# A change to a kernel

A Trainium2 kernel in Tile for eight cores. Each change is traced through the code before it is run; then its result is given, and at the end why.

## The inputs

From the reference program:

~~~python
D_MODEL = 1024
BATCH = 1
SEQ = 2048
DEPTH = 1
N_MIXERS = 2
HEAD_DIM = 64
MIX_WIDTH = 3 * D_MODEL // 4
MEM_WIDTH = D_MODEL - MIX_WIDTH
MEM_HEADS = 4
MEM_HEAD_DIM = MEM_WIDTH // MEM_HEADS
MEM_TOKENS = 256
RWKV_HEADS = MIX_WIDTH // HEAD_DIM
DECAY_LORA = 64
ICLR_LORA = 64
GATE_LORA = 128
RWKV_COLS = 3 * MIX_WIDTH + DECAY_LORA + ICLR_LORA + GATE_LORA
RWKV_IN = RWKV_COLS + MEM_WIDTH
DIFF_HEADS = MIX_WIDTH // (2 * HEAD_DIM)
DIFF_IN = 3 * MIX_WIDTH + MEM_WIDTH
D_FF = 4 * D_MODEL
N_RWKV_LAYERS = (DEPTH + N_MIXERS - 1) // N_MIXERS
N_DIFF_LAYERS = DEPTH // N_MIXERS
Q_BLOCK = 128
RMS_EPS = 1e-6
GN_EPS = 64e-5
kernel_name = "rwkv7_diffattn_alibi_memxattn_hybrid"
~~~

The reference program's inputs, by name, type and shape, before any split over the cores:

~~~text
x: bfloat16 [1, 2048, 1024]
mem: bfloat16 [1, 256, 1024]
norm_mix_g: bfloat16 [1, 1024]
norm_ffn_g: bfloat16 [1, 1024]
w_out: bfloat16 [1, 1024, 1024]
w_ff1: bfloat16 [1, 1024, 4096]
w_ff2: bfloat16 [1, 4096, 1024]
mem_norm_g: bfloat16 [1024]
w_mem_kv: bfloat16 [1024, 512]
mem_q_norm_g: bfloat16 [1, 64]
mem_k_norm_g: bfloat16 [1, 64]
rw_in: bfloat16 [1, 1024, 2816]
rw_mu: bfloat16 [1, 2560]
rw_w0: bfloat16 [1, 768]
rw_w2: bfloat16 [1, 64, 768]
rw_a0: bfloat16 [1, 768]
rw_a2: bfloat16 [1, 64, 768]
rw_g2: bfloat16 [1, 128, 768]
rw_k_k: bfloat16 [1, 768]
rw_k_a: bfloat16 [1, 768]
rw_r_k: bfloat16 [1, 12, 64]
rw_lnx_g: bfloat16 [1, 768]
rw_lnx_b: bfloat16 [1, 768]
df_in: bfloat16 [0, 1024, 2560]
df_q_norm_g: bfloat16 [0, 2, 64]
df_k_norm_g: bfloat16 [0, 2, 64]
df_lq1: bfloat16 [0, 64]
df_lk1: bfloat16 [0, 64]
df_lq2: bfloat16 [0, 64]
df_lk2: bfloat16 [0, 64]
df_subln_g: bfloat16 [0, 128]
~~~

## The kernel

This version passes the check below. Parts that the changes do not touch are left out, as marked.

~~~python
import numpy as np
import ml_dtypes
import concourse.bass as bass
from concourse import mybir
BF = mybir.dt.bfloat16
F32 = mybir.dt.float32
A = mybir.AluOpType
AF = mybir.ActivationFunctionType
AX = mybir.AxisListType
P = 128
CW = float(np.exp(-0.5))
GROUPS = [list(range(8))]
def input_shard_spec():
    return {}
def _const_table():
    p = np.arange(128)
    q = p % 64
    c64 = np.arange(64)
    cols = []
    pos = {}
    def add(name, arr):
        pos[name] = (sum(a.shape[1] for a in cols), arr.shape[1])
        cols.append(arr.astype(np.float32))
# ... lines 24 to 34 left out
    def lev(m):
        return ((q[:, None] // m) % 2 == 1) & ((c64[None, :] // m) == (q[:, None] // m) - 1)
# ... lines 37 to 47 left out
class _Program:
    def __init__(self, ap_type):
        self.ap_type = ap_type
        self.ops = []
        self.mem = {}
        self.spans = {}
        self.last = None
        self.banks = {}
        self.touch = {}
    def span(self, ap):
# ... lines 58 to 70 left out
        return self.spans[key]
    def add(self, eng, fn, outs, reads, cost, lat=0.0, dma=0, after=(), bonus=0.0, behind=(), mode=None):
        o = _Op()
        o.eng, o.cost, o.lat, o.dma, o.bonus, o.mode, o.succs = eng, cost, lat, dma, bonus, mode, []
        i = len(self.ops)
        preds = {}
        if eng == "PE" and self.last == (i - 1, outs[0].tensor.name) and self.ops[-1].mode == mode and self.ops[-1].cost + cost < 0.45:
            o = self.ops[-1]
            i -= 1
            preds = o.preds
            o.fn, o.cost = o.fn + [fn], o.cost + cost
        else:
            self.ops.append(o)
            o.fn, o.preds = [fn], preds
        self.last = (i, outs[0].tensor.name) if eng == "PE" else None
        def edge(j, raw):
            if j == i:
                return
            p = self.ops[j]
            if p.eng == eng and not p.dma and not p.lat:
                d = 0.13 if raw and eng != "PE" else 0.0
            elif p.eng == "PE":
                d = 0.2
            else:
                d = 0.155
            preds[j] = max(preds.get(j, 0.0), d)
        for aps, w in ((reads, False), (outs, True)):
            for ap in aps:
                if str(ap.space) == "DRAM":
                    continue
                h, b = self.span(ap)
                log = self.mem.setdefault(ap.tensor.name, [])
                keep = []
                for ent in log:
                    j, eh, eb, ew = ent
                    if (eh & h) and (eb & b) and j != i:
                        if w or ew:
                            edge(j, ew and not w)
                        if w and (eh | h) == h and (b == -1 or (eb | b) == b):
                            continue
                    keep.append(ent)
                keep.append((i, h, b, w))
                if ap.tensor.name in self.banks:
                    self.touch.setdefault(ap.tensor.name, []).append(i)
                self.mem[ap.tensor.name] = keep
        for j in after:
            edge(j, False)
        for j in behind:
            preds.setdefault(j, -1.0)
        return i
    def prepare(self):
        ops = self.ops
        for i, o in enumerate(ops):
            for j in o.preds:
                ops[j].succs.append(i)
        for i in range(len(ops) - 1, -1, -1):
            o = ops[i]
            o.pri = max([ops[q].pri + max(ops[q].preds[i], 0.0) for q in o.succs], default=0.0) + o.cost + o.lat
# ... lines 129 to 216 left out
    def gaps(self, order, t_min, margin):
        start = {i: t for t, i in order}
        uses = {}
        for name, ids in self.touch.items():
            ev = sorted((start[i], i) for i in set(ids))
            uses[name] = ([t for t, _ in ev], [i for _, i in ev])
        end = 0.0
        out = {}
        for t, i in order:
# ... lines 226 to 229 left out
            if t > t_min and n > 0:
                for name, (ts, ids) in uses.items():
                    k = int(np.searchsorted(ts, t - 1e-6))
                    if 0 < k < len(ids):
                        p, q = self.ops[ids[k - 1]], self.ops[ids[k]]
                        if p.eng != "PE" and q.eng == "PE" and ts[k - 1] + p.cost + margin < end:
                            out[i] = (name, min(n, 30))
                            break
            end = max(end, t + o.cost)
        return out
class _Engine:
    def __init__(self, prog, name, real):
        self.prog, self.name, self.real = prog, name, real
    def __getattr__(self, m):
        prog, name, real = self.prog, self.name, getattr(self.real, m)
        def call(*args, after=(), bonus=0.0, behind=(), **kw):
            vals = list(args) + list(kw.values())
            aps = [v for v in vals if isinstance(v, prog.ap_type)]
            fn = lambda: real(*args, **kw)
            if not aps:
                return prog.add(name, fn, [], [], 1.3, after=after, bonus=bonus)
            out = kw["out"] if "out" in kw else aps[0]
            outs = [out] + ([kw["accum_out"]] if kw.get("accum_out") is not None else [])
# ... lines 253 to 259 left out
            if m == "dma_start":
                return prog.add(name, fn, outs, reads, 0.45 if name == "Pool" else 0.38, dma=nb, after=after, bonus=bonus, behind=behind)
            for r in reads:
                k = 1
# ... lines 264 to 274 left out
            elif name == "ACT":
                cost = 0.06 + n * 0.00083 + (0.09 if len(reads) > 1 else 0.0) + (0.09 if len(outs) > 1 else 0.0)
            elif name == "Pool":
                cost = 0.13 + n * 0.0019
            elif m == "tensor_tensor_scan":
# ... lines 280 to 284 left out
            mode = (reads[0].shape[0] > 64, out.shape[0] > 64) if name == "PE" else None
            return prog.add(name, fn, outs, reads, cost, after=after, bonus=bonus, mode=mode)
        return call
class _Recorder:
    def __init__(self, prog, nc):
        self.tensor = _Engine(prog, "PE", nc.tensor)
        self.vector = _Engine(prog, "DVE", nc.vector)
        self.scalar = _Engine(prog, "ACT", nc.scalar)
        self.gpsimd = _Engine(prog, "Pool", nc.gpsimd)
        self.sync = _Engine(prog, "SP", nc.sync)
def kernel(tc, ins, outs):
    nc = tc.nc
    out = outs[0]
    TOK = 256
    NCH = 4
    NG = 3
    HS = (slice(0, 64), slice(64, 128))
    tab, pos = _const_table()
    tab_d = nc.inline_tensor(tab, name="ctab")
    flag_np = np.ones((8, 128), np.float32)
    flag_np[0, :] = 0.0
    flag_d = nc.inline_tensor(flag_np, name="cflag")
    cst_p = tc.sbuf_pool(name="cst", bufs=1)
    wts_p = tc.sbuf_pool(name="wts", bufs=1)
    ps_p = tc.psum_pool(name="ps", bufs=1)
    cst, wts, psp = cst_p.__enter__(), wts_p.__enter__(), ps_p.__enter__()
    grp_p = tc.sbuf_pool(name="grp", bufs=1)
    grp = grp_p.__enter__()
    pid_sp = nc.sync.partition_id()
    pid_v = nc.vector.partition_id()
    PB = {"z": 2, "c2": 1, "c3": 1, "x": 1, "c0": 1, "c1": 1, "m": 1}
    bank = {(t, i): psp.tile([P, 512], F32, name="bank_%s%d" % (t, i)) for t, n in PB.items() for i in range(n)}
    prog = _Program(type(bank["m", 0]))
    prog.banks = {b.tensor.name: b for b in bank.values()}
    R = _Recorder(prog, nc)
    turn = {}
    def view(flat, shape, dt):
        n = 1
        for d in shape[1:]:
            n *= d
        if flat.dtype != dt:
            flat = flat.bitcast(dt)
        ap = flat[0:shape[0], 0:n]
        if len(shape) > 2:
            ax = "abcd"[:len(shape) - 1]
            ap = ap.rearrange("p (%s) -> p %s" % (" ".join(ax), " ".join(ax)), **{a: d for a, d in zip(ax, shape[1:])})
        return ap
    def rotate(tag, n):
        i = turn.get(tag, 0)
        turn[tag] = i + 1
        return i % n
    def ps(shape, dt=F32, name="ps", tag="m"):
        return view(bank[tag, rotate("ps" + tag, PB[tag])], shape, dt)
    SHARE = {}
    for names, tag, n in (
        ("sw lnk lny", "f2", 2), ("rbm", "rbm", 1),
        ("xsq memt memT whi", "t4", 4), ("ev", "ev", 2), ("k", "k", 2), ("r", "r", 2), ("v", "v", 3),
        ("pr pT lnm xh wpr", "t2", 3),
        ("kr y", "kr", 2), ("sq ysq sqm rn rry", "sq", 3), ("g", "g", 1),
    ):
        for nm in names.split():
            SHARE[nm] = (tag, n)
    own = {}
    def G(name, shape, dt=BF, bufs=2, at=None):
        tag, bufs = SHARE.get(name, (name, bufs))
        i = rotate(tag, bufs) if at is None else at
        if (tag, i) not in own:
            n = mybir.dt.size(dt)
            for d in shape[1:]:
                n *= d
            own[tag, i] = grp.tile([P, 2064 if tag == "t4" else n // 2], BF, name="%s_%d" % (tag, i))
        return view(own[tag, i], shape, dt)
    def W(name, at, shape):
        if ("w", at) not in own:
            own["w", at] = wts.tile([P, 2048], BF, name="w_%d" % at)
        return view(own["w", at], shape, BF)
    pre = {}
    def act(stage, *args, **kw):
        return R.scalar.activation(*args, after=() if stage is None else (pre[stage],), **kw)
    x_in = ins["x"][0]
    pre["ln0"] = R.scalar.preload_act_table_set("natural_log_exp_and_others")
    xt = [cst.tile([P, 1024], BF, name="x%d" % a) for a in range(2)]
    xh = G("xh", (2, 1024))
    first = []
    R.vector.memset(xh[:], 0.0)
    ct = cst.tile([P, tab.shape[1]], BF, name="ct")
    R.scalar.dma_start(out=ct[:], in_=tab_d[:, :])
    for a in range(2):
        R.sync.dma_start(out=xt[a][:], in_=x_in[bass.ds(pid_sp * TOK + a * 128, 128), :], bonus=1e4)
    xblk = x_in.rearrange("(b p) d -> b p d", p=128)
    R.sync.dma_start(out=xh[0:1, :], in_=xblk[bass.ds((pid_sp * 2 + 15) % 16, 1), 127, :])
    def C(name):
        o, n = pos[name]
        return ct[:, o:o + n]
    ident = C("ident")
    i2 = C("i2")
    vpos = {}
    vt = [cst.tile([P, 128], BF, name="vt%d" % i) for i in range(2)]
# ... lines 383 to 385 left out
    def vload(i, name, ap, n, eng):
        vpos[name] = (i, nrow[i])
        j = eng.dma_start(out=vt[i][nrow[i]:nrow[i] + n, :], in_=ap, bonus=5e3)
        if i == 0:
            first.append(j)
        nrow[i] += n
    r128 = lambda ap: ap.rearrange("(j p) -> j p", p=128)
    vload(0, "gmix", r128(ins["norm_mix_g"][0]), 8, R.sync)
    vload(0, "mu", r128(ins["rw_mu"][0]), 20, R.sync)
    vload(0, "w0", r128(ins["rw_w0"][0]), 6, R.sync)
    vload(0, "a0", r128(ins["rw_a0"][0]), 6, R.sync)
    vload(0, "kk", r128(ins["rw_k_k"][0]), 6, R.sync)
    vload(0, "ka", r128(ins["rw_k_a"][0]), 6, R.sync)
    fl = cst.tile([P, 1], F32, name="fl")
    R.sync.dma_start(out=fl[:], in_=flag_d[bass.ds(pid_sp, 1), :].rearrange("a p -> p a"))
    vload(1, "rk", ins["rw_r_k"][0].rearrange("(j two) d -> j (two d)", two=2), 6, R.gpsimd)
    vload(1, "lg", r128(ins["rw_lnx_g"][0]), 6, R.gpsimd)
    vload(1, "lb", r128(ins["rw_lnx_b"][0]), 6, R.gpsimd)
    vload(1, "gffn", r128(ins["norm_ffn_g"][0]), 8, R.gpsimd)
    vload(1, "gmem", r128(ins["mem_norm_g"]), 8, R.gpsimd)
    for m, src in (("mq", "mem_q_norm_g"), ("mk", "mem_k_norm_g")):
        vpos[m] = (1, nrow[1])
        for hh in range(2):
            R.gpsimd.dma_start(out=vt[1][nrow[1]:nrow[1] + 1, hh * 64:hh * 64 + 64], in_=ins[src][0:1, :])
        nrow[1] += 1
    rw = ins["rw_in"][0].rearrange("(k p) c -> p k c", p=128)
    rwt = {}
    SLOT = {9: 0, 3: 1, 0: 2, 6: 3, 10: 4, 4: 6, 1: 7, 7: 0, 5: 1, 2: 2, 8: 3}
    def load_rw(g):
        t = W("rw", SLOT[g], [P, 8, 256])
        R.sync.dma_start(out=t[:], in_=rw[:, :, g * 256:g * 256 + 256], bonus=2e3 if g == 9 else 0.0, behind=first)
        rwt[g] = t
    load_rw(9)
    w2t = cst.tile([P, 768], BF, name="w2a2")
    R.sync.dma_start(out=w2t[0:64, :], in_=ins["rw_w2"][0], bonus=1e3, behind=first)
    R.sync.dma_start(out=w2t[64:128, :], in_=ins["rw_a2"][0], bonus=1e3, behind=first)
    g2t = cst.tile([P, 768], BF, name="g2")
    for g in (3, 0, 6):
        load_rw(g)
    load_rw(10)
    wkv = ins["w_mem_kv"].rearrange("(k p) c -> p k c", p=128)
    wkvt = []
    def load_kv(g):
        t = W("wkv", (5, 6)[g], [P, 8, 256])
        R.sync.dma_start(out=t[:], in_=wkv[:, :, g * 256:g * 256 + 256], behind=first)
        wkvt.append(t)
    load_kv(0)
    for g in (4, 1):
        load_rw(g)
    memt = G("memt", (P, 2, 1024), at=0)
    R.sync.dma_start(out=memt[:], in_=ins["mem"][0].rearrange("(a p) d -> p a d", p=128), behind=first)
    R.sync.dma_start(out=g2t[:], in_=ins["rw_g2"][0], behind=first)
    wov = ins["w_out"][0].rearrange("(g b p) c -> g p b c", b=2, p=128)
    wot = [None] * 4
    def load_wo(g):
        t = W("wo", (0, 1, 2, 7)[g], [P, 2, 1024])
        R.sync.dma_start(out=t[:], in_=wov[g])
        wot[g] = t
    vec = [None, None]
    def load_vec(i):
        pv = ps([P, nrow[i]], BF, name="pv", tag="z")
        R.tensor.transpose(pv[:], vt[i][0:nrow[i], :], ident[0:nrow[i], 0:nrow[i]])
        v = cst.tile([P, nrow[i]], F32, name="vec%d" % i)
        R.vector.tensor_copy(v[:], pv[:])
        vec[i] = v
    def Vr(name, n):
        i, c = vpos[name]
        return vec[i][:, c:c + n]
    def V(name, j):
        i, c = vpos[name]
        return vec[i][:, c + j:c + j + 1]
    eps = cst.tile([P, 3], F32, name="eps")
    R.gpsimd.memset(eps[:, 0:1], 1e-6)
    R.gpsimd.memset(eps[:, 1:2], 64e-5)
    R.gpsimd.memset(eps[:, 2:3], float(15.0 * np.log(2.0)))
    rz = cst.tile([P, 512], BF, name="rz")
    R.gpsimd.tensor_copy(rz[:].rearrange("p (a b) -> p a b", a=8), C("reset")[:, None, :].to_broadcast([P, 8, 64]))
    wz = cst.tile([P, 256], BF, name="wz")
    R.vector.memset(wz[:], 0.0)
    def warm(n):
        pw_ = ps([P, 256], name="pwarm", tag="x")
        for i in range(2 * n):
            R.tensor.matmul(pw_[:], lhsT=wz[:, 0:128], rhs=wz[:], start=True, stop=True)
    def transpose_raw(dst, src, eng):
        rows = src.shape[0]
        pt = ps([P, 8, rows], BF, name="ptr", tag="z")
        for k in range(8):
            R.tensor.transpose(pt[:, k, :], src[:, k * 128:k * 128 + 128], ident[0:rows, 0:rows])
        if eng is nc.scalar:
            R.scalar.copy(dst, pt[:])
        else:
            R.vector.tensor_copy(dst, pt[:])
    def rstd_bcast(rb, src, n, stage):
        sq = G("xsq", (P, 8, n), at=0)
        R.vector.tensor_tensor(sq[:], src, src, A.mult)
        pm = ps([P, n], name="pms", tag="z")
        for k in range(8):
            R.tensor.matmul(pm[:], lhsT=C("ones"), rhs=sq[:, k, :], start=(k == 0), stop=(k == 7))
        act(stage, rb, pm[:], AF.Ln, bias=eps[:, 0:1], scale=1.0 / 1024)
        return act(stage, rb, rb, AF.Exp, scale=-0.5)
    xT = cst.tile([P, 8, 258], BF, name="xT")
    hT = cst.tile([P, 8, 258], BF, name="hT")
    rb = cst.tile([P, 258], F32, name="rb")
# ... lines 489 to 491 left out
    xhT = cst.tile([P, 8, 2], BF, name="xhT")
    transpose_raw(xhT[:], xh[:], nc.vector)
    R.gpsimd.tensor_copy(xT[:, :, 1:2], xhT[:, :, 0:1])
    sqx = G("xsq", (P, 8, 258), at=1)
    pm = ps([P, 257], name="pms", tag="z")
    for sl in (slice(130, 258), slice(1, 130)):
        R.vector.tensor_tensor(sqx[:, :, sl], xT[:, :, sl], xT[:, :, sl], A.mult)
    for sl in (slice(130, 258), slice(1, 130)):
        for k in range(8):
            R.tensor.matmul(pm[:, sl.start - 1:sl.stop - 1], lhsT=C("ones"), rhs=sqx[:, k, sl], start=(k == 0), stop=(k == 7))
    act("ln0", rb[:, 1:258], pm[:], AF.Ln, bias=eps[:, 0:1], scale=1.0 / 1024)
    last_exp = act("ln0", rb[:, 1:258], rb[:, 1:258], AF.Exp, scale=-0.5)
    warm(6)
    load_vec(0)
    oka = cst.tile([P, 6], F32, name="oka")
    R.vector.tensor_scalar(oka[:], Vr("ka", 6), -1.0, 1.0, A.mult, A.add)
    omu = cst.tile([P, 20], F32, name="omu")
    R.vector.tensor_scalar(omu[:], Vr("mu", 20), -1.0, 1.0, A.mult, A.add)
    R.vector.tensor_tensor(rb[:, 1:2], rb[:, 1:2], fl[:], A.mult)
    for k in range(8):
        R.vector.scalar_tensor_tensor(hT[:, k, 1:258], xT[:, k, 1:258], V("gmix", k), rb[:, 1:258], A.mult, A.mult)
    def split_weights(w, gname, at):
        hi = G("whi", (P, 8, 256), at=at)
        for k4 in range(4):
            pr = G("wpr", (P, 2, 256), F32)
            ks = slice(k4 * 2, k4 * 2 + 2)
            R.gpsimd.tensor_tensor(pr[:], w[:, ks, :], Vr(gname, 8)[:, ks][:, :, None].to_broadcast([P, 2, 256]), A.mult)
            R.scalar.copy(hi[:, ks, :], pr[:])
            R.gpsimd.tensor_tensor(w[:, ks, :], pr[:], hi[:, ks, :], A.subtract)
        return hi, w
    def proj(ctile, dst, tag="z"):
        pz = ps([P, 257], name="pz", tag=tag)
        w = rwt[ctile // 2]
        o = (ctile % 2) * 128
        for k in range(8):
            R.tensor.matmul(pz[:], lhsT=w[:, k, o:o + 128], rhs=hT[:, k, 1:258], start=(k == 0), stop=(k == 7))
        tmp = G("sh", (P, TOK), bufs=3)
        act(None, tmp[:], pz[:, 0:TOK], AF.Copy, scale=V("mu", ctile))
        R.vector.scalar_tensor_tensor(dst, pz[:, 1:257], omu[:, ctile:ctile + 1], tmp[:], A.mult, A.add)
    lo = cst.tile([P, 2, TOK], BF, name="lora")
    for i in range(2):
        proj(18 + i, lo[:, i, :])
    load_rw(7)
    f8 = lambda t: t[:].rearrange("p j (c t) -> p (j c) t", c=NCH)
    f1 = lambda t: t[:].rearrange("p a b -> p (a b)")
    SH = (P, 2, TOK)
    SU = (P, 8, 64)
    D = [dict() for _ in range(NG)]
    def projs(g):
        k_, r_, v_ = G("k", SH), G("r", SH), G("v", SH)
        tags = ("z", "c0", "z", "c1", "m", "z") if g == 0 else ("z", "c2", "z", "c3", "m", "z") if g == 1 else ("z", "z", "z", "z", "z", "z")
        for n, dst in enumerate((k_, r_, v_)):
            for i in range(2):
                proj((6, 0, 12)[n] + 2 * g + i, dst[:, i, :], tags[2 * n + i])
        D[g].update(k=k_, r=r_, v=v_)
    projs(0)
    for g in (5, 2, 8):
        load_rw(g)
    pre["sig"] = R.scalar.preload_act_table_set("sigmoid_and_others", after=(last_exp,))
    sigs = []
    sigs.append(act("sig", lo[0:64, 0, :], lo[0:64, 0, :], AF.Tanh))
    css, as_ = [], []
    for g in range(NG):
        pw = ps([P, 2, TOK], name="pw", tag=("c0", "c1", "c2")[g])
        pw2 = ps([P, 2, TOK], name="pw2", tag=("c3", "m", "x")[g])
        for pp, h, vn in ((pw, HS[0], "w0"), (pw2, HS[1], "a0")):
            row = vpos[vn][1] + 2 * g
            R.tensor.matmul(pp[:], lhsT=vt[0][:], rhs=ident[:, row:row + 2][:, :, None].to_broadcast([P, 2, TOK]), start=True, stop=False)
            for i in range(2):
                j = 2 * g + i
                R.tensor.matmul(pp[:, i, :], lhsT=w2t[h, j * 128:j * 128 + 128], rhs=lo[h, 0, :], start=False, stop=(i == 1))
        sw = G("sw", (P, 2, TOK), F32)
        a_ = G("a", (P, 2, TOK), bufs=3)
        sigs.append(act("sig", sw[:], pw[:], AF.Sigmoid))
        sigs.append(act("sig", a_[:], pw2[:], AF.Sigmoid))
        cs = G("cs", (P, 2, TOK), F32, bufs=3)
        R.vector.tensor_tensor_scan(cs[:].rearrange("p a b -> p (a b)"), rz[:], sw[:].rearrange("p a b -> p (a b)"), 0.0, A.mult, A.add)
        css.append(cs)
        as_.append(a_)
    sigs.append(act("sig", lo[:, 1, :], lo[:, 1, :], AF.Sigmoid))
    pre["ln1"] = R.scalar.preload_act_table_set("natural_log_exp_and_others", after=sigs)
    def prep(g):
        d = D[g]
        k_, r_, v_ = d["k"], d["r"], d["v"]
        cs, a_ = css[g], as_[g]
        Ew = G("Ew", (P, 8, 66))
        R.gpsimd.memset(Ew[:, :, 0:2], 1.0)
        act("ln1", Ew[:, :, 2:66], f8(cs), AF.Exp, scale=-CW)
        Ei = G("Ei", SU)
        act("ln1", Ei[:], f8(cs), AF.Exp, scale=CW)
        kr = G("kr", SH)
        for i in range(2):
            R.vector.tensor_scalar(kr[:, i, :], k_[:, i, :], V("kk", 2 * g + i), None, A.mult)
        sq = G("sq", SH)
        R.vector.tensor_tensor(sq[:], kr[:], kr[:], A.mult)
        pss = ps([P, 512], name="pss", tag="z")
        R.tensor.matmul(pss[:], lhsT=C("bones"), rhs=f1(sq), start=True, stop=True)
        lnk = G("lnk", (P, 512), F32)
        R.vector.tensor_scalar(lnk[:], pss[:], 1e-24, float(2.0 ** 30), A.max, A.mult)
        act("ln1", lnk[:], lnk[:], AF.Ln)
        rn = G("rn", SH)
        pre["mema"] = act("ln1", f1(rn), lnk[:], AF.Exp, scale=-0.5, bias=eps[:, 2:3])
        kk = kr
        R.vector.tensor_tensor(kk[:], kr[:], rn[:], A.mult)
        AR = G("AR", (P, 8, 2, 64), bufs=3)
        R.vector.tensor_tensor(AR[:, :, 0, :], f8(kk), Ew[:, :, 1:65], A.mult)
        Bt = G("Bt", SU, bufs=3)
        kka = Bt[:].rearrange("p (j c) t -> p j (c t)", j=2)
        R.vector.tensor_tensor(kka, kk[:], a_[:], A.mult)
        R.vector.tensor_tensor(Bt[:], Bt[:], Ei[:], A.mult)
        R.vector.tensor_tensor(AR[:, :, 1, :], f8(r_), Ew[:, :, 2:66], A.mult)
        for i in range(2):
            j = 2 * g + i
            R.vector.tensor_scalar(a_[:, i, :], a_[:, i, :], V("ka", j), oka[:, j:j + 1], A.mult, A.add)
        kp = k_
        R.vector.tensor_tensor(kp[:], k_[:], a_[:], A.mult)
        Kt = G("Kt", SU, bufs=3)
        R.vector.tensor_tensor(Kt[:], f8(kp), Ei[:], A.mult)
        wc = G("wc", (P, 8), F32)
        R.gpsimd.tensor_copy(wc[:], Ew[:, :, 65])
        dW = G("dW", SU, bufs=3)
        R.gpsimd.tensor_tensor(dW[:], i2[:, None, :].to_broadcast([P, 8, 64]), wc[:, :, None].to_broadcast([P, 8, 64]), A.mult)
        rk = G("rkp", SH)
        pre["memp"] = R.gpsimd.tensor_tensor(rk[:], r_[:], kp[:], A.mult)
        d.update(AR=AR, Bt=Bt, Kt=Kt, dW=dW, rk=rk)
    ml = C("mlev").rearrange("p (a b) -> p a b", a=5)
    def scan(g):
# ... lines 619 to 640 left out
            pt = ps([P, 4, 2, 64], name="pt", tag="c%d" % ((2 * g + jj) % 4))
# ... lines 642 to 659 left out
        DD, XI = [], []
        for jj in range(2):
# ... lines 662 to 666 left out
            xi = G("xi%d" % ((2 * g + jj) % 4), (P, 4, 64), bufs=1)
            R.gpsimd.tensor_tensor(xi[:], X3s[jj][:, :, 0, :], i2[:, None, :].to_broadcast([P, 4, 64]), A.add)
            XI.append(xi)
        for l in range(5):
            for jj in range(2):
# ... lines 672 to 677 left out
                F = G("F%d" % ck, (P, 4, 64), bufs=1)
                R.vector.tensor_tensor(F[:], pf[:], ml[:, l][:, None, :].to_broadcast([P, 4, 64]), A.mult)
                pd = ps([P, 4, 2, 64], name="pd", tag="c%d" % ck)
                dd = G("dd%d" % ck, (P, 4, 2, 64), bufs=2)
# ... lines 682 to 686 left out
                if l < 4:
                    R.scalar.copy(dd[:], pd[:])
                else:
                    act(None, dd[:, :, 1, :], pd[:, :, 1, :], AF.Copy, scale=-1.0)
                DD[jj] = dd
        Rg, PT = G("Rg", SU, bufs=3), G("PT", SU)
        for jj in range(2):
# ... lines 694 to 697 left out
            U = G("U%d" % ((2 * g + jj) % 4), (P, 4, 2, 64), bufs=1)
            pre["mem"] = R.scalar.copy(U[:].rearrange("p a b c -> p a (b c)"), pu[:])
            UU.append(U)
            prp = ps([P, 2, 4, 64], name="prp", tag="c%d" % ((2 * g + jj) % 4))
            for i in range(4):
                u = 4 * jj + i
                for h in HS:
                    R.tensor.matmul(prp[h, 1, i, :], lhsT=U[h, i, 1, :], rhs=TMs[jj][h, i, 3, :], start=True, stop=True)
                    R.tensor.matmul(prp[h, 0, i, :], lhsT=U[h, i, 1, :], rhs=X3s[jj][h, i, 2, :], start=True, stop=True)
            R.vector.tensor_tensor(PT[:, 4 * jj:4 * jj + 4, :], prp[:, 1], dW[:, 4 * jj:4 * jj + 4, :], A.add)
            R.vector.tensor_tensor(Rg[:, 4 * jj:4 * jj + 4, :], prp[:, 0], AR[:, 4 * jj:4 * jj + 4, 1, :], A.add)
        E = G("E", (P, 3, 2, 2, 64))
        mine = G("mine", (P, 2, 2, 64))
        for c in range(4):
            pe = ps([P, 2, 128], name="pe", tag="c%d" % (2 * g % 4))
            for jj in range(2):
                u = 4 * jj + c
                TM, U = TMs[jj], UU[jj]
# ... lines 716 to 731 left out
            else:
                R.scalar.copy(dst, pe[:])
        d.update(mine=mine, E=E, Rg=Rg, X3s=X3s, RKs=RKs, TMs=TMs, UU=UU)
    def exchange(g):
        d = D[g]
        mine = d["mine"]
        ev = G("ev", (P, 8, 256), bufs=3)
        def send():
            with tc.collective(replica_groups=GROUPS, shared_outs=[ev[:]], sems=1) as cc:
                (recv,) = cc.sems
                cc.remote_dma_broadcast_einops(ev[:], mine[:].rearrange("p a b c -> p (a b c)"), remote_sem=recv, repeat="R p f -> S p R f")
                cc.wait_inc(recv, 16, acquire=[ev[:]])
        prog.add("Pool", send, [ev[:]], [mine[:]], 0.06, lat=4.9)
        d["ev"] = ev
    def gate(g):
        d = D[g]
        g_, gl, bvg = G("g", SH), G("gl", SH, bufs=3), G("bvg", SH, bufs=3)
        pgt = ps([P, 2, TOK], name="pgt")
        for i in range(2):
            j = 2 * g + i
            R.tensor.matmul(pgt[:, i, :], lhsT=g2t[:, j * 128:j * 128 + 128], rhs=lo[:, 1, :], start=True, stop=True)
        R.scalar.copy(g_[:], pgt[:])
        for i in range(2):
            act(None, gl[:, i, :], pgt[:, i, :], AF.Copy, scale=V("lg", 2 * g + i))
        pb = ps([P, 2, TOK], name="pb")
        for i in range(2):
            R.tensor.matmul(pb[:, i, :], lhsT=rkb[:, 2 * g + i, :], rhs=d["rk"][:, i, :], start=True, stop=True)
        R.vector.tensor_tensor(bvg[:], pb[:], d["v"][:], A.mult)
        for i in range(2):
            R.vector.scalar_tensor_tensor(bvg[:, i, :], bvg[:, i, :], V("lb", 2 * g + i), g_[:, i, :], A.add, A.mult)
        d.update(gl=gl, bvg=bvg)
    def local_out(g):
        d = D[g]
        E, Rg = d["E"], d["Rg"]
        Gm = G("Gm", (P, 2, 3, 64), bufs=3)
        tag = "c1" if g == 2 else "m"
        pg = ps([P, 2, 3, 64], name="pg", tag=tag)
        for jj in range(2):
            for c in range(1, 4):
                for h in HS:
                    R.tensor.matmul(pg[h, jj, c - 1, :], lhsT=E[h, c - 1, jj, 1, :], rhs=Rg[h, 4 * jj + c, :], start=True, stop=True)
        R.scalar.copy(Gm[:], pg[:])
        Yl = G("Yl", SU, bufs=3)
        for jj in range(2):
            py = ps([P, 4, 64], name="py", tag=tag)
            for c in range(4):
                u = 4 * jj + c
                for h in HS:
                    R.tensor.matmul(py[h, c, :], lhsT=d["UU"][jj][h, c, 0, :], rhs=d["X3s"][jj][h, c, 2, :], start=True, stop=False)
                    if c:
                        R.tensor.matmul(py[h, c, :], lhsT=E[h, c - 1, jj, 0, :], rhs=Rg[h, u, :], start=False, stop=False)
                    R.tensor.matmul(py[h, c, :], lhsT=d["TMs"][jj][h, c, 2, :], rhs=d["RKs"][jj][h, c, 1, :], start=False, stop=True)
            R.scalar.copy(Yl[:, 4 * jj:4 * jj + 4, :], py[:])
        d.update(Gm=Gm, Yl=Yl)
    mix = cst.tile([P, 8, TOK], BF, name="mix")
    def chain(g):
        d = D[g]
        ev = d["ev"]
        Xall = G("Xall", (P, 8, 128), bufs=1)
        R.gpsimd.memset(Xall[:, 0, :], 0.0)
        pxs = ps([P, 4, 2, 64], name="px", tag=("x", "c2", "c0")[g])
        for t in range(7):
            e = ev[:, t, :].rearrange("p (j b k) -> p j b k", j=2, b=2)
            dst = Xall[:, t + 1, :].rearrange("p (j k) -> p j k", j=2)
            if t == 0:
                R.vector.tensor_copy(dst, e[:, :, 0, :])
                continue
            px = pxs[:, t % 4]
            for jj in range(2):
                for h in HS:
                    R.tensor.matmul(px[h, jj, :], lhsT=e[h, jj, 1, :], rhs=Xall[h, t, jj * 64:jj * 64 + 64], start=True, stop=True)
            R.vector.tensor_tensor(dst, px[:], e[:, :, 0, :], A.add)
        xin = G("xin", (P, 128))
        R.vector.tensor_copy(xin[:], Xall[:, bass.ds(pid_v, 1), :].rearrange("p a b -> p (a b)"))
        py = ps([P, 2, 4, 64], name="pyx", tag=("x", "c3", "c1")[g])
        yf = py[:].rearrange("p a b c -> p (a b c)")
        R.tensor.matmul(yf, lhsT=ident, rhs=f1(d["Yl"]), start=True, stop=False)
        for jj in range(2):
            for h in HS:
                R.tensor.matmul(py[h, jj, 0, :], lhsT=xin[h, jj * 64:jj * 64 + 64], rhs=d["Rg"][h, 4 * jj, :], start=False, stop=False)
                R.tensor.matmul(py[h, jj, 1:4, :], lhsT=xin[h, jj * 64:jj * 64 + 64], rhs=d["Gm"][h, jj, :, :], start=False, stop=(jj == 1))
        sq = G("ysq", (P, 512))
        R.scalar.activation(sq[:], yf, AF.Square)
        y = G("y", (P, 512))
        R.vector.tensor_tensor(y[:], yf, f1(d["gl"]), A.mult)
        pvr = ps([P, 512], name="pvr", tag=("z", "c2", "c0")[g])
        R.tensor.matmul(pvr[:], lhsT=C("bones"), rhs=sq[:], start=True, stop=True)
        ln = G("lny", (P, 512), F32)
        act("ln1", ln[:], pvr[:], AF.Ln, bias=eps[:, 1:2], scale=1.0 / 64)
        rr = G("rry", (P, 512))
        act("ln1", rr[:], ln[:], AF.Exp, scale=-0.5)
        R.vector.tensor_tensor(y[:], y[:], rr[:], A.mult)
        R.vector.tensor_tensor(mix[:, 2 * g:2 * g + 2, :].rearrange("p a b -> p (a b)"), y[:], f1(d["bvg"]), A.add)
    kmem = cst.tile([P, 2, 256], F32, name="kmem")
    vmem = cst.tile([P, 2, 256], BF, name="vmem")
    qn = cst.tile([P, 2, TOK], F32, name="qn")
    def qk_proj(dst, ws, src, scale, gname):
        pk = ps([P, 2, 256], name="pk")
        for c in range(2):
            for k in range(8):
                for i in range(2):
                    R.tensor.matmul(pk[:, c, :], lhsT=ws[i][:, k, c * 128:c * 128 + 128], rhs=src(k), start=(k == 0 and i == 0), stop=(k == 7 and i == 1))
        R.vector.tensor_tensor(dst[:], pk[:], scale[:, None, :].to_broadcast([P, 2, 256]), A.mult)
        kf = dst[:].rearrange("p a b -> p (a b)")
        sq = G("sqm", (P, 512))
        R.scalar.activation(sq[:], kf, AF.Square)
        pq = ps([P, 512], name="pq")
        R.tensor.matmul(pq[:], lhsT=C("bones"), rhs=sq[:], start=True, stop=True)
        ln = G("lnm", (P, 512), F32, bufs=1)
        act("ln1", ln[:], pq[:], AF.Ln, bias=eps[:, 0:1], scale=1.0 / 64)
        act("ln1", ln[:], ln[:], AF.Exp, scale=-0.5)
        R.vector.scalar_tensor_tensor(kf, kf, V(gname, 0), ln[:], A.mult, A.mult)
    M = {}
    def mem_norm():
        memT = G("memT", (P, 8, 256), at=1)
        for a in range(2):
            transpose_raw(memT[:, :, a * 128:a * 128 + 128], memt[:, a, :], nc.scalar)
        rbm = G("rbm", (P, 256), F32)
        rstd_bcast(rbm[:], memT[:], 256, "ln1")
        M.update(memT=memT, rbm=rbm)
    def mem_k():
        memT = M["memT"]
        qk_proj(kmem, M["klo"], lambda k: memT[:, k, :], M["rbm"], "mk")
    def mem_v():
        memT, rbm = M["memT"], M["rbm"]
        for k in range(8):
            R.vector.scalar_tensor_tensor(memT[:, k, :], memT[:, k, :], V("gmem", k), rbm[:], A.mult, A.mult)
        pvv = ps([P, 2, 256], name="pvv")
        for a in range(2):
            for k in range(8):
                R.tensor.matmul(pvv[:, a, :], lhsT=memT[:, k, a * 128:a * 128 + 128], rhs=wkvt[1][:, k, :], start=(k == 0), stop=(k == 7))
        R.scalar.copy(vmem[:], pvv[:])
    def mem_attn():
        for a in range(2):
            ts = slice(a * 128, a * 128 + 128)
            pr = G("pr", (P, 4, 256), bufs=1)
            sums = G("sums", (P, 4), F32)
            for hp in range(2):
                h = HS[hp]
                psc = ps([P, 2, 256], name="psc", tag="mx"[hp])
                for c in range(2):
                    R.tensor.matmul(psc[:, c, :], lhsT=qn[h, c, ts], rhs=kmem[h, c, :], start=True, stop=True)
                mx = G("mx", (P, 2), F32)
                R.vector.reduce_max(mx[:], psc[:], axis=AX.X)
                R.vector.tensor_scalar(mx[:], mx[:], -0.125, None, A.mult)
                for c in range(2):
                    act("ln1", pr[:, 2 * c + hp, :], psc[:, c, :], AF.Exp, bias=mx[:, c:c + 1], scale=0.125, accum_out=sums[:, 2 * c + hp:2 * c + hp + 1])
            rs = G("rs", (P, 4), F32)
            R.vector.reciprocal(rs[:], sums[:])
            for hd in range(4):
                R.vector.tensor_scalar(pr[:, hd, :], pr[:, hd, :], rs[:, hd:hd + 1], None, A.mult)
            ptp = ps([P, 8, 128], BF, name="ptp", tag="m")
            for hd in range(4):
                for m in range(2):
                    R.tensor.transpose(ptp[:, hd * 2 + m, :], pr[:, hd, m * 128:m * 128 + 128], ident)
            pT = G("pT", (P, 8, 128), bufs=1)
            R.scalar.copy(pT[:], ptp[:])
            po = ps([P, 2, 128], name="po", tag="x")
            for hd in range(4):
                o = HS[hd % 2]
                for m in range(2):
                    R.tensor.matmul(po[o, hd // 2, :], lhsT=vmem[:, m, hd * 64:hd * 64 + 64], rhs=pT[:, hd * 2 + m, :], start=(m == 0), stop=(m == 1))
            R.scalar.copy(mix[:, 6:8, ts], po[:])
    prep(0)
    projs(1)
    load_kv(1)
    load_wo(3)
    load_wo(0)
    load_vec(1)
    rkb = cst.tile([P, 6, 128], BF, name="rkb")
    for j in range(6):
        R.gpsimd.tensor_scalar(rkb[:, j, :], C("bones"), V("rk", j), None, A.mult)
    scan(0)
    gate(0)
    prep(1)
    projs(2)
    load_wo(1)
    load_wo(2)
    exchange(0)
    qlo = split_weights(rwt[10], "gmix", 2)
    qk_proj(qn, qlo, lambda k: xT[:, k, 2:258], rb[:, 2:258], "mq")
    scan(1)
    gate(1)
    local_out(0)
    prep(2)
    exchange(1)
    mem_norm()
    M["klo"] = split_weights(wkvt[0], "gmem", 2)
    mem_k()
    mem_v()
    chain(0)
    scan(2)
    gate(2)
    exchange(2)
    local_out(1)
    chain(1)
    mem_attn()
    local_out(2)
    chain(2)
    rst = cst.tile([P, 2], F32, name="rst")
    ss = cst.tile([P, 4], F32, name="ss")
    h2T = hT
    pos_ = []
    korder = [0, 1, 2, 3, 6, 7, 4, 5]
    def out_proj(po, c, ks):
        for k in ks:
            R.tensor.matmul(po[:, c % 2, :], lhsT=wot[k // 2][:, k % 2, c * 128:c * 128 + 128], rhs=mix[:, k, :], start=False, stop=False)
    for b in range(4):
        po = ps([P, 2, TOK], name="pwo", tag=("z", "z", "c2", "c3")[b])
        pos_.append(po)
        R.tensor.matmul(po[:], lhsT=ident, rhs=xT[:, 2 * b:2 * b + 2, 2:258], start=True, stop=False)
    for ks in (korder[:2], korder[2:4], korder[4:6]):
        for b in range(4):
            for c in (2 * b, 2 * b + 1):
                out_proj(pos_[b], c, ks)
    for b in range(4):
        out_proj(pos_[b], 2 * b, korder[6:])
        out_proj(pos_[b], 2 * b + 1, korder[6:])
        R.tensor.matmul(pos_[b][:, :, TOK - 1:TOK], lhsT=wz[:, 0:128], rhs=wz[:, 0:2].rearrange("p (a b) -> p a b", b=1), start=False, stop=True)
        for c in (2 * b, 2 * b + 1):
            if b % 2 == 0:
                act(None, h2T[:, c, 2:258], pos_[b][:, c % 2, :], AF.Copy, scale=V("gffn", c))
        if b % 2:
            R.vector.tensor_tensor(h2T[:, 2 * b:2 * b + 2, 2:258], pos_[b][:], Vr("gffn", 8)[:, 2 * b:2 * b + 2, None].to_broadcast([P, 2, TOK]), A.mult)
    for b in range(4):
        if b % 2:
            R.vector.tensor_copy(xT[:, 2 * b:2 * b + 2, 2:258], pos_[b][:], bonus=-99.0)
        else:
            R.scalar.copy(xT[:, 2 * b:2 * b + 2, 2:258], pos_[b][:], bonus=-99.0)
    f1v = ins["w_ff1"][0].rearrange("(k p) c -> p k c", p=128)
    ff1t = []
    def load_ff1(g, eng):
        t = W("ff", (3, 4, 5, 6, 7, 0, 1, 2)[g % 8], [P, 8, 256])
        eng.dma_start(out=t[:], in_=f1v[:, :, g * 256:g * 256 + 256])
        ff1t.append(t)
    for g in range(8):
        load_ff1(g, R.sync)
    ET = mybir.EngineType
    with tc.manual_schedule(engines={ET.PE, ET.Activation, ET.DVE, ET.Pool, ET.SP}):
        sched = prog.search(1200)
        print("PLAN", sched[-1][0])
        busy = {}
        for t, i in sched:
            o = prog.ops[i]
            k = (o.eng, int(t // 10)); busy[k] = busy.get(k, 0) + o.cost
        for e in ("PE", "DVE", "ACT", "Pool", "SP"):
            print("PLAN", e, [round(10 * busy.get((e, b), 0)) for b in range(18)])
        warm_up = prog.gaps(sched, 8.0, 0.5)
        print("PLAN", len(warm_up), sum(n for _, n in warm_up.values()))
        for _, i in sched:
            if i in warm_up:
                for _ in range(warm_up[i][1]):
                    nc.tensor.matmul(prog.banks[warm_up[i][0]][:, 0:256], lhsT=wz[:, 0:128], rhs=wz[:], start=True, stop=True)
            for f in prog.ops[i].fn:
                f()
    grp_p.__exit__(None, None, None)
    fin_p = tc.sbuf_pool(name="fin", bufs=1)
    fin = fin_p.__enter__()
    f2v = ins["w_ff2"][0].rearrange("(g b p) c -> g p b c", b=8, p=128)
    ff2t = {}
    def load_ff2(i):
        q, b = divmod(i, 4)
        t = fin.tile([P, 8, 256], BF, name="ffb%d_%d" % (q, b))
        nc.sync.dma_start(out=t[:], in_=f2v[b, :, :, q * 256:q * 256 + 256])
        ff2t[q, b] = t
    sp = tc.manual_schedule(engines={ET.SP})
# ... lines 998 to 1000 left out
    def finish_x2(a):
        pt = ps([P, 8, 128], BF, name="px2", tag="z")
        for k in range(8):
            nc.tensor.transpose(pt[:, k, :], xT[:, k, 2 + a * 128:130 + a * 128], ident)
        nc.scalar.copy(xt[a][:], pt[:].rearrange("p a b -> p (a b)"))
        junk = fin.tile([P, 1024], BF, tag="junk", name="junk")
        nc.scalar.activation(junk[:], xt[a][:], AF.Square, accum_out=ss[:, a:a + 1])
        nc.scalar.activation(ss[:, 2 + a:3 + a], ss[:, a:a + 1], AF.Ln, bias=eps[:, 0:1], scale=1.0 / 1024)
        nc.scalar.activation(rst[:, a:a + 1], ss[:, 2 + a:3 + a], AF.Exp, scale=-1.0)
    uT = fin.tile([P, 32, TOK], BF, name="uT")
    for b in range(16):
# ... lines 1012 to 1017 left out
        if b < 8:
            load_ff1(b + 8, nc.sync)
        if b < 13:
            load_ff2(b + 3)
        rl = fin.tile([P, 512], BF, tag="rl", name="rl", bufs=3)
# ... lines 1023 to 1027 left out
    gats = [fin.tile([P, 8, 256 * len(toks)], BF, name="gat%d" % n) for n, (q, toks) in enumerate(pieces)]
    tail = fin.tile([P, 1], BF, name="tail")
    with tc.collective(replica_groups=GROUPS, shared_outs=[t[:] for t in gats], sems=len(pieces)) as cc, tc.manual_schedule(engines={ET.Activation, ET.SP}):
        held = []
        for n, (q, toks) in enumerate(pieces):
            c0 = 256 * q
            yo = fin.tile([P, len(toks), 256], BF, name="yo%d" % n)
# ... lines 1035 to 1038 left out
            for i, a in enumerate(toks):
                nc.vector.scalar_tensor_tensor(yo[:, i, :], acc[a][:], rst[:, a:a + 1], xt[a][:, c0:c0 + 256], A.mult, A.add)
            cc.remote_dma_broadcast_einops(gats[n][:], yo[:].rearrange("p a b -> p (a b)"), remote_sem=cc.sems[n], repeat="R p f -> S p R f")
            cc.wait_inc(cc.sems[n], 16, acquire=[gats[n][:]])
            if n == len(pieces) - 1:
                nc.scalar.copy(tail[:], yo[:, 0, 0:1])
            for dma, dst, src in held:
                dma(out=dst, in_=src)
            held = []
            for i, a in enumerate(toks):
                one = ((nc.sync if a == 0 else nc.scalar).dma_start, ov[:, :, a, c0:c0 + 256], gats[n][:, :, i * 256:i * 256 + 256])
                if n == len(pieces) - 2:
                    held.append((nc.scalar.dma_start, *one[1:]))
                elif n == len(pieces) - 1:
                    nc.sync.dma_start(out=one[1], in_=one[2])
                else:
                    one[0](out=one[1], in_=one[2])
# ... lines 1056 to 1060 left out
~~~

## The check

Each version is built for the chip and then run in the instruction-level simulator with its race detector on. The run must end, and the outputs must be finite and agree with the reference within bounds. A version can fail by a data race, a semaphore race, a deadlock, NaN or inf, wrong values, a read of memory that it has not written, or a refusal by the build. The simulator fills memory that was never written with NaN and refuses most reads of bytes that still belong to an earlier tile. Tile gives a tile its slot at its first write; tiles of one tag take their slots in the order in which the code first writes them, while other ready work may be reordered; a deadlock over slots is found when the kernel is built.

## Change 1, to the kernel above

~~~diff
--- before.py
+++ after.py
@@ -337,8 +337,8 @@
         return view(bank[tag, rotate("ps" + tag, PB[tag])], shape, dt)
     SHARE = {}
     for names, tag, n in (
-        ("sw lnk lny", "f2", 2), ("rbm", "rbm", 1),
-        ("xsq memt memT whi", "t4", 4), ("ev", "ev", 2), ("k", "k", 2), ("r", "r", 2), ("v", "v", 3),
+        ("sw lnk lny", "f2", 2),
+        ("xsq memx whi", "t4", 4), ("ev", "ev", 2), ("k", "k", 2), ("r", "r", 2), ("v", "v", 3),
         ("pr pT lnm xh wpr", "t2", 3),
         ("kr y", "kr", 2), ("sq ysq sqm rn rry", "sq", 3), ("g", "g", 1),
     ):
@@ -432,8 +432,8 @@
     load_kv(0)
     for g in (4, 1):
         load_rw(g)
-    memt = G("memt", (P, 2, 1024), at=0)
-    R.sync.dma_start(out=memt[:], in_=ins["mem"][0].rearrange("(a p) d -> p a d", p=128), behind=first)
+    memt = G("memt", (32, 1024), bufs=1)
+    R.sync.dma_start(out=memt[:], in_=ins["mem"][0][bass.ds(pid_sp * 32, 32), :], behind=first)
     R.sync.dma_start(out=g2t[:], in_=ins["rw_g2"][0], behind=first)
     wov = ins["w_out"][0].rearrange("(g b p) c -> g p b c", b=2, p=128)
     wot = [None] * 4
@@ -822,7 +822,6 @@
         act("ln1", rr[:], ln[:], AF.Exp, scale=-0.5)
         R.vector.tensor_tensor(y[:], y[:], rr[:], A.mult)
         R.vector.tensor_tensor(mix[:, 2 * g:2 * g + 2, :].rearrange("p a b -> p (a b)"), y[:], f1(d["bvg"]), A.add)
-    kmem = cst.tile([P, 2, 256], F32, name="kmem")
     vmem = cst.tile([P, 2, 256], BF, name="vmem")
     qn = cst.tile([P, 2, TOK], F32, name="qn")
     def qk_proj(dst, ws, src, scale, gname):
@@ -842,26 +841,64 @@
         act("ln1", ln[:], ln[:], AF.Exp, scale=-0.5)
         R.vector.scalar_tensor_tensor(kf, kf, V(gname, 0), ln[:], A.mult, A.mult)
     M = {}
-    def mem_norm():
-        memT = G("memT", (P, 8, 256), at=1)
-        for a in range(2):
-            transpose_raw(memT[:, :, a * 128:a * 128 + 128], memt[:, a, :], nc.scalar)
-        rbm = G("rbm", (P, 256), F32)
-        rstd_bcast(rbm[:], memT[:], 256, "ln1")
-        M.update(memT=memT, rbm=rbm)
-    def mem_k():
-        memT = M["memT"]
-        qk_proj(kmem, M["klo"], lambda k: memT[:, k, :], M["rbm"], "mk")
+    def mem_kv():
+        memT = G("memT", (P, 8, 32), bufs=1)
+        transpose_raw(memT[:], memt[:], nc.vector)
+        rbm = G("rbm", (P, 32), F32, bufs=1)
+        sq = G("msq", (P, 8, 32), bufs=1)
+        R.vector.tensor_tensor(sq[:], memT[:], memT[:], A.mult)
+        pm = ps([P, 32], name="pmm", tag="z")
+        for k in range(8):
+            R.tensor.matmul(pm[:], lhsT=C("ones"), rhs=sq[:, k, :], start=(k == 0), stop=(k == 7))
+        act("ln1", rbm[:], pm[:], AF.Ln, bias=eps[:, 0:1], scale=1.0 / 1024)
+        act("ln1", rbm[:], rbm[:], AF.Exp, scale=-0.5)
+        xg = G("xg", (P, 8, 32), F32, bufs=1)
+        R.vector.tensor_tensor(xg[:], memT[:], Vr("gmem", 8)[:, :, None].to_broadcast([P, 8, 32]), A.mult)
+        xp = G("xp", (P, 8, 2, 32), bufs=1)
+        R.vector.tensor_copy(xp[:, :, 0, :], xg[:])
+        R.vector.tensor_tensor(xp[:, :, 1, :], xg[:], xp[:, :, 0, :], A.subtract)
+        pk = ps([P, 2, 2, 32], name="pmk")
+        for c in range(2):
+            for k in range(8):
+                R.tensor.matmul(pk[:, c, :, :], lhsT=wkvt[0][:, k, c * 128:c * 128 + 128], rhs=xp[:, k, :, :], start=(k == 0), stop=(k == 7))
+        kn = G("kn", (P, 2, 32), F32, bufs=1)
+        R.vector.tensor_copy(kn[:], pk[:, :, 0, :])
+        R.vector.tensor_tensor(kn[:], kn[:], pk[:, :, 1, :], A.add)
+        rbb = rbm[:, None, :].to_broadcast([P, 2, 32])
+        R.vector.tensor_tensor(kn[:], kn[:], rbb, A.mult)
+        knf = kn[:].rearrange("p a b -> p (a b)")
+        sqk = G("msq", (P, 64), bufs=1)
+        R.scalar.activation(sqk[:], knf, AF.Square)
+        pq = ps([P, 64], name="pmq")
+        R.tensor.matmul(pq[:], lhsT=C("bones"), rhs=sqk[:], start=True, stop=True)
+        ln = G("lnmk", (P, 64), F32, bufs=1)
+        act("ln1", ln[:], pq[:], AF.Ln, bias=eps[:, 0:1], scale=1.0 / 64)
+        act("ln1", ln[:], ln[:], AF.Exp, scale=-0.5)
+        mm = G("mmine", (P, 192), bufs=1)
+        R.vector.scalar_tensor_tensor(G("mmine", (P, 64), F32, bufs=1)[:], knf, V("mk", 0), ln[:], A.mult, A.mult)
+        pv = ps([P, 2, 32], name="pmv")
+        for c in range(2):
+            for k in range(8):
+                R.tensor.matmul(pv[:, c, :], lhsT=wkvt[1][:, k, c * 128:c * 128 + 128], rhs=xp[:, k, 0, :], start=(k == 0), stop=(k == 7))
+        R.vector.tensor_tensor(mm[:, 128:192].rearrange("p (a b) -> p a b", a=2), pv[:], rbb, A.mult)
+        memx = G("memx", (P, 8, 192), at=1)
+        def send():
+            with tc.collective(replica_groups=GROUPS, shared_outs=[memx[:]], sems=1) as cc:
+                (recv,) = cc.sems
+                cc.remote_dma_broadcast_einops(memx[:], mm[:], remote_sem=recv, repeat="R p f -> S p R f")
+                cc.wait_inc(recv, 16, acquire=[memx[:]])
+        prog.add("Pool", send, [memx[:]], [mm[:]], 0.06, lat=4.0)
     def mem_v():
-        memT, rbm = M["memT"], M["rbm"]
-        for k in range(8):
-            R.vector.scalar_tensor_tensor(memT[:, k, :], memT[:, k, :], V("gmem", k), rbm[:], A.mult, A.mult)
-        pvv = ps([P, 2, 256], name="pvv")
-        for a in range(2):
-            for k in range(8):
-                R.tensor.matmul(pvv[:, a, :], lhsT=memT[:, k, a * 128:a * 128 + 128], rhs=wkvt[1][:, k, :], start=(k == 0), stop=(k == 7))
-        R.scalar.copy(vmem[:], pvv[:])
+        memx = G("memx", (P, 8, 192), at=1)
+        vt_ = G("vTc", (P, 2, 8, 32), bufs=1)
+        R.gpsimd.tensor_copy(vt_[:], memx[:, :, 128:192].rearrange("p r (c t) -> p c r t", c=2))
+        pt = ps([P, 2, 2, 128], BF, name="pmt")
+        for m in range(2):
+            for c in range(2):
+                R.tensor.transpose(pt[:, m, c, :], vt_[:, c, m * 4:m * 4 + 4, :].rearrange("p a b -> p (a b)"), ident)
+        R.scalar.copy(vmem[:].rearrange("p a (c b) -> p a c b", c=2), pt[:])
     def mem_attn():
+        kx = G("memx", (P, 8, 96), F32, at=1)
         for a in range(2):
             ts = slice(a * 128, a * 128 + 128)
             pr = G("pr", (P, 4, 256), bufs=1)
@@ -870,7 +907,7 @@
                 h = HS[hp]
                 psc = ps([P, 2, 256], name="psc", tag="mx"[hp])
                 for c in range(2):
-                    R.tensor.matmul(psc[:, c, :], lhsT=qn[h, c, ts], rhs=kmem[h, c, :], start=True, stop=True)
+                    R.tensor.matmul(psc[:, c, :].rearrange("p (r t) -> p r t", r=8), lhsT=qn[h, c, ts], rhs=kx[h, :, c * 32:c * 32 + 32], start=True, stop=True)
                 mx = G("mx", (P, 2), F32)
                 R.vector.reduce_max(mx[:], psc[:], axis=AX.X)
                 R.vector.tensor_scalar(mx[:], mx[:], -0.125, None, A.mult)
@@ -915,16 +952,14 @@
     local_out(0)
     prep(2)
     exchange(1)
-    mem_norm()
-    M["klo"] = split_weights(wkvt[0], "gmem", 2)
-    mem_k()
-    mem_v()
+    mem_kv()
     chain(0)
     scan(2)
     gate(2)
     exchange(2)
     local_out(1)
     chain(1)
+    mem_v()
     mem_attn()
     local_out(2)
     chain(2)
~~~

### Trace

1. The diff, hunk by hunk.
 - SHARE: tag "rbm" goes. On "t4", `memt` and `memT` are replaced by `memx`.
 - Load: `memt` becomes a (32,1024) tile of its own, filled from rows `pid_sp * 32` onward of `mem`.
 - `kmem` is deleted from pool cst.
 - `mem_norm` and `mem_k` are replaced by `mem_kv`. It adds single tiles memT, rbm, msq, xg, xp, kn, lnmk and mmine, uses banks z and m, and adds one collective with one semaphore into `memx` (t4 slot 1).
 - `mem_v` now rearranges and transposes V through vTc and bank m.
 - `mem_attn` takes K from an F32 view of `memx`.
 - Call order: `mem_kv()` replaces four calls, and `mem_v()` moves to after `chain(1)`.

2. Load and transpose. Each core reads rows 32·pid to 32·pid+31. Core 0 reads 0..31, core 3 reads 96..127, core 7 reads 224..255, all inside 256. `view` gives `flat[0:32, 0:1024]` of a 1024-column tile. `transpose_raw` has rows = 32, so pt is [128,8,32] BF, 512 bytes of one z bank. `ident[0:32, 0:32]` matches K = 32. The transposes read only the 32 written partitions. Each output run is 32 bf16 elements, even in length and starting on a 64-byte boundary, which meets what the Trainium skill's PSUM page requires of a 2-byte transpose. This closes.

3. View sizes for names reused at different shapes.
 - `msq`: first use has 256 columns, second has 64. It fits.
 - `mmine`: first use is (P,192) BF, 384 bytes. The nested call has bufs=1, so it rotates to slot 0 again. It bitcasts to 96 F32 and takes 0:64, which is bytes 0..255. V goes to bf16 columns 128:192, bytes 256..383. The two writes are disjoint and cover all 384 bytes.
 - `memx`: 8·192 = 1536 columns of 2064. The F32 view (P,8,96) has 768 of 1032 elements, and its row step of 384 bytes equals the bf16 row of 192.

4. Projection of K. xg = memT·gmem in F32. xp[...,0,:] is its bf16 value and xp[...,1,:] the residue. `wkvt[0]` stays the raw bf16 weight and is no longer overwritten. For c=0, k=0..7 writes pk[:,0,:,:], 64 columns. The c=1 group starts after the first has stopped. Its start flag clears bits of the whole bank but no data, and the finished group needs no more adds. Could the sum of halves read two PSUM inputs, the second of which would come back as zeros? No: `tensor_copy(kn[:], pk[:, :, 0, :])` comes first, then kn (SBUF) plus pk[:, :, 1, :]. One PSUM operand each, so this closes.

5. Normalisation. `pm` sums squares over all channels of each local token, and rbm becomes its rstd as [128,32]. It multiplies kn by token, as before. `bones` sums each 64-channel head, the bias is 1e-6 and the scale 1/64. Then knf·mk·ln is the old formula on 64 columns instead of 512. `Vr("gmem", 8)` and `V("mk", 0)` live in vec[1], filled by `load_vec(1)` before `scan(0)`. The ACT functions Ln and Exp carry stage "ln1". Splitting x·g rather than w·g leaves an error of the same small order.

6. V. pv is [channel, c, 32 tokens] from x·g in bf16, then multiplied by rbb. `wkvt[1]` is appended by `load_kv(1)` before mem_kv. Slot 6 held rwt[4] earlier, whose readers are logged before that load. The operands pv (PSUM) and rbb (SBUF) are legal on VectorE.

7. The collective. Three lines repeat the form of `exchange`: `shared_outs=[memx[:]]`, the broadcast with `remote_sem=recv`, and `cc.wait_inc(recv, 16, acquire=[memx[:]])`. Is the semaphore shared with another transfer? No, each call opens its own with sems=1. Could a peer write over live bytes of slot 1? The earlier tenant is `sqx`, read by the PE sums at the start. `prog.add` with outs [memx] places the send after them, and `shared_outs` names the buffer to the collective. whi uses slot 2. Each sender fills [p, R, 192]: core 0 bytes 0..383, core 3 bytes 1152..1535, core 7 bytes 2688..3071. These are disjoint.

8. Payload type. Two thirds of `mm` is F32 bits moved as bf16. Source and destination are both bf16, so no cast alters them. Low halves can look like bf16 NaN patterns. Whether the simulator objects to such patterns inside a DMA copy does not follow from the printed code. No compute instruction reads those bytes as bf16: `mem_v` takes columns 128:192 only, and `mem_attn` reads the rest as F32. This leaves a residual risk only.

9. Consumption of V. vt_[p,c,r,t] comes from memx. This is a GpSimd copy with SBUF on both sides, so legal. For m=0, ranks 0..3 with t=0..31 give 128 contiguous columns, tokens 0..127. For m=1, ranks 4..7 give 128..255. pt[:, m, c, :] has tokens on partitions and channels c·128 onward. The copy to vmem with `p a (c b)` puts them at [token, m, c·128+b], which `vmem[:, m, hd*64:...]` expects. 512 bf16 elements fit the m bank.

10. Consumption of K. The output psc[:, c, :] as [128,8,32] matches rhs kx[h, :, c*32:c*32+32] as [64,8,32]. Column r·32+t is token r·32+t, agreeing with V. lhsT qn and rhs kx are both F32. The farthest rank, r=7 with c=1, uses F32 704..735, written by the send from mm's bytes 128..255. Readers follow the send in recorded order. The byte overlap between F32 and bf16 views is judged in span, whose lines are left out. The changed code gives no ground for a miss there.

11. Removed pieces. `kmem`, `M["klo"]`, `mem_norm` and `mem_k` have no printed reader left. Fewer rotations on z, t2 and sq shift slots. The tenants of t2 are all 1024 columns and those of sq all 512, so sizes agree. No tenant is held across a full rotation: pr and pT alternate over three slots, and sq is consumed before rn's two successors. The pwo tiles still take both z banks, in either order.

12. Order and deadlock. Every core issues the same plan, so the extra collective has the same place on each Pool queue. mem_kv needs only local data and loaded weights, and nothing before its send waits for memx. `mem_v` after `chain(1)` still precedes `mem_attn`. No cycle appears.

13. Space in bytes per partition. Added: memt 2048, memT 512, rbm 128, msq 512, xg 1024, xp 1024, kn 256, lnmk 256, mmine 384, vTc 1024, together 7168. Freed: kmem 2048, old rbm 1024, and t4 slot 0 4128 since the one printed `G` call left with at=0 is in `rstd_bcast`, which no printed line calls any more, together 7200. The total falls by 32. Three left-out lines near the xT setup could still use slot 0, which cannot be seen.

14. Weighing. No printed line yields a fault. The riskiest new access is the F32 read of `memx` in `mem_attn`. It is closed by the 384-byte row step equal in both views, by the two writes of `mm` covering all 384 bytes, and by `acquire=[memx[:]]`. Residual risks are NaN-like halves in the copied payload and unseen space or span details. The forecast is that the version passes.

Verdict before the run: it passes the check (chance of passing: 77 in 100).

### Result

The version produced NaN or inf.

~~~text
concourse.bass_interp.WorkerFailure: Worker process crashed during simulation: 1 (exit code 1), 5 (exit code 1), 7 (exit code 1)
Worker 1 raised bass_rust.NonfiniteError: mmine_0_255 has 26 nan elements, 0.10579427083333333%
(The other workers' errors are in this exception's `raised`, and on stderr.)
~~~

## Trying a fix

Step 8 left this as a residual risk. Worker 1 counts 26 NaN elements in `mmine_0_255`; 26 of 128·192 = 24576 is the printed 0.1058%, so `mm` was read whole as bf16 by the broadcast in `send`. Its columns 0:128 are halves of the F32 result written through `G("mmine", (P, 64), F32, bufs=1)`, and a low half can carry a NaN pattern. A repair must give the transfer a type in which every element is a number. F32 views of both ends do this: K is F32 already, and a pair of finite bf16 V values has a finite F32 exponent. The other sends, of `mine` and `yo`, carry real bf16.

~~~diff
--- before.py
+++ after.py
@@ -882,5 +882,6 @@
                 R.tensor.matmul(pv[:, c, :], lhsT=wkvt[1][:, k, c * 128:c * 128 + 128], rhs=xp[:, k, 0, :], start=(k == 0), stop=(k == 7))
         R.vector.tensor_tensor(mm[:, 128:192].rearrange("p (a b) -> p a b", a=2), pv[:], rbb, A.mult)
-        memx = G("memx", (P, 8, 192), at=1)
+        memx = G("memx", (P, 8, 96), F32, at=1)
+        mm = G("mmine", (P, 96), F32, bufs=1)
         def send():
             with tc.collective(replica_groups=GROUPS, shared_outs=[memx[:]], sems=1) as cc:
~~~

The send now reads 96 F32 elements per partition, the same 384 bytes, and fills `memx` with the 384-byte row step that both readers expect. No tile, slot, semaphore or byte is added. The V write is recorded before `mm` is rebound, so the dependency on it stays, by bytes of one tile. The new risk is that the broadcast is given views cast to F32, which no other printed send does; a fault behind the first crash is also possible. Chance of passing: 77 in 100.

The patched version passed the check.

The run confirms that F32 operands in the send are enough; the patched version was not run on a chip. The patch only quiets the check: the same 384 bytes per partition still travel from `mm` to the same addresses in `memx`, and both readers keep their views. It adds no order, gives up no part of the change, and the printed code shows no other send that needs mending.

## Why change 1 failed

The deciding rule follows from the message and the passing run together: the simulator judges finiteness in the dtype of the access, here an operand of the transfer. `G` allocates every tile as `BF` and only the view differs, so in the patched version the storage of `mm` is still bf16 and only the operand became fp32. Before the change this send did not exist, and each core computed K for all 256 memory tokens into its own F32 `kmem`.

On a chip these bytes would be moved unchanged and read back as fp32, so only the checker objects.

The trace in hindsight. Step 8 met the real cause and let it go: "Whether the simulator objects to such patterns inside a DMA copy does not follow from the printed code." It then argued that no compute instruction reads those bytes as bf16, which leaves the transfer's own operand unjudged. A low half has an all-ones exponent field by chance about once in 256, and 128 · 64 = 8192 halves give some 32 such patterns per core, nearly all of them NaN: close to certain before any run. Step 14 left this as a residual risk and named the F32 read of `memx` as the riskiest access, although the bf16 read of `mm[:]` in the send comes first and is the one that no step had closed.

The byte counts in steps 7, 10 and 13 hold on recount.

To carry over. When a change packs fp32 data into a bf16 tile to send both in one transfer, count the low halves that decode as NaN or inf in the dtype of the transfer's operand, since this simulator checks that operand even when every later reader uses the right view.
